# A change to a kernel

A Trainium2 kernel in raw Bass. Each change is traced through the code before it is run; then its result is given, and at the end why.

## The inputs

From the reference program:

~~~python
D_MODEL = 1024
BATCH = 1
SEQ = 512
DEPTH = 1
HG_HEADS = 4
HG_KDIM = 128
HG_VDIM = 128
HG_WIDTH = HG_HEADS * HG_VDIM
HG_FDIM = HG_HEADS * HG_KDIM
HG_CHUNK = 64
ATT_HEADS = 4
ATT_HEAD_DIM = 128
ATT_WIDTH = ATT_HEADS * ATT_HEAD_DIM
IDX_HEADS = 8
IDX_DIM = 64
INDEX_TOPK_MAX = 256
QUERY_BLOCK = 128
D_MIX = HG_WIDTH + ATT_WIDTH
ROPE_THETA = 500000.0
ROPE_FRACTION = 4
D_FF = -(-8 * D_MODEL // (3 * 256)) * 256
N_MOD = 6
EPS = 1e-6
IN_SIZES = (HG_FDIM, HG_FDIM, HG_WIDTH, HG_WIDTH,
            ATT_WIDTH, ATT_WIDTH, ATT_WIDTH,
            IDX_HEADS * IDX_DIM, IDX_DIM, IDX_HEADS)
D_IN = sum(IN_SIZES)
kernel_name = "hymba_hgrn2_dsa_block"
_drawn_inputs = setup_inputs
def setup_inputs(seed: int = 0) -> dict:
    key = jax.random.key(seed)
    ks = jax.random.split(key, 20)
    nrm = lambda k, shape, s: jax.random.normal(k, shape, jnp.float32) * s
    gain = lambda k, shape: 1.0 + 0.02 * jax.random.normal(k, shape, jnp.float32)
    x = nrm(ks[0], (BATCH, SEQ, D_MODEL), 1.0)
    c = nrm(ks[1], (BATCH, D_MODEL), 1.0)
    positions = (jnp.arange(SEQ, dtype=jnp.int32)[None, :]
                 + jax.random.randint(ks[2], (BATCH, 1), 0, 4096, dtype=jnp.int32))
    return {
        "x": x,
        "c": c,
        "positions": positions,
        "w_ada": nrm(ks[3], (DEPTH, D_MODEL, N_MOD * D_MODEL), 0.5 * D_MODEL ** -0.5),
        "b_ada": nrm(ks[4], (DEPTH, N_MOD * D_MODEL), 0.01),
        "norm_pre_mix": gain(ks[5], (DEPTH, D_MODEL)),
        "norm_post_mix": gain(ks[6], (DEPTH, D_MODEL)),
        "norm_pre_ffn": gain(ks[7], (DEPTH, D_MODEL)),
        "norm_post_ffn": gain(ks[8], (DEPTH, D_MODEL)),
        "w_in": nrm(ks[9], (DEPTH, D_MODEL, D_IN), D_MODEL ** -0.5),
        "hgrn_lower_bound": nrm(ks[10], (DEPTH + 1, HG_FDIM), 1.0),
        "hgrn_out_norm": gain(ks[11], (DEPTH, HG_WIDTH)),
        "idx_k_norm_w": gain(ks[12], (DEPTH, IDX_DIM)),
        "idx_k_norm_b": nrm(ks[13], (DEPTH, IDX_DIM), 0.02),
        "w_out": nrm(ks[14], (DEPTH, D_MIX, D_MODEL), D_MIX ** -0.5),
        "w_ffn_in": nrm(ks[15], (DEPTH, D_MODEL, 2 * D_FF), D_MODEL ** -0.5),
        "w_ffn_out": nrm(ks[16], (DEPTH, D_FF, D_MODEL), D_FF ** -0.5),
    }
def setup_inputs(seed=0):
    import zlib
    import numpy as np
    out = dict(_drawn_inputs(seed))
    spreads = {}
    factors = {'b_ada': 3.092,
     'norm_pre_mix': 4.832,
     'norm_post_mix': 8.0,
     'norm_pre_ffn': 22.583,
     'norm_post_ffn': 35.699,
     'hgrn_out_norm': 8.0,
     'idx_k_norm_w': 8.0,
     'idx_k_norm_b': 8.0}
    for name, (base, spread) in spreads.items():
        noise = np.random.default_rng([zlib.crc32(name.encode()), seed]).standard_normal(out[name].shape)
        drawn = base * np.exp(spread * noise) if base else spread * noise
        out[name] = __import__('jax').numpy.asarray(drawn.astype(out[name].dtype))
    for name, factor in factors.items():
        out[name] = (out[name] * factor).astype(out[name].dtype)
    return out
~~~

## The kernel

This version passes the check below. Parts that the changes do not touch are left out, as marked.

~~~python
from contextlib import ExitStack
import numpy as np
import concourse.bass as bass
from concourse import mybir
P = 128
D_MODEL = 1024
SEQ = 512
HG_HEADS = 4
ATT_HEADS = 4
HEAD = 128
IDX_HEADS = 8
IDX_DIM = 64
TOPK = min(256, SEQ // 4)
D_FF = -(-8 * D_MODEL // (3 * 256)) * 256
ROPE_THETA = 500000.0
EPS = 1e-6
KT = D_MODEL // P
TT = SEQ // P
FT = D_FF // P
COL_Q, COL_F, COL_I, COL_G = 0, 512, 1024, 1536
COL_AQ, COL_AK, COL_AV, COL_IQ, COL_IK = 2048, 2560, 3072, 3584, 4096
IK_COLS = IDX_DIM + IDX_HEADS
D_IN = COL_IK + IK_COLS
G_IDX, G_HG, G_ATT, G_OUT, G_FIN, G_FOUT = 0, 5, 21, 33, 41, 85
N_GROUPS = G_FOUT + FT
U_HG, U_ATT, U_OUT, U_FIN, U_FOUT = (1, 1, 1, 2), (5, 5, 5), (9, 9, 9, 6), (11, 11, 11, 8), (22, 22, 22, 19)
ADA_COLS = 512
START_ADA, HG_ADA = KT, 2 * HG_HEADS
LEVELS = 10
ROUNDS = TOPK // 8
NEG = -1e30
TAKEN = -3e38
C_BADA, C_PRE_MIX, C_POST_MIX, C_PRE_FFN, C_POST_FFN, C_ONORM, C_LB = 0, 48, 56, 64, 72, 80, 84
N_PRM = 92
def build(nc, x, c, positions, w_ada, b_ada, norm_pre_mix, norm_post_mix, norm_pre_ffn, norm_post_ffn, w_in,
          hgrn_lower_bound, hgrn_out_norm, idx_k_norm_w, idx_k_norm_b, w_out, w_ffn_in, w_ffn_out, rope_const, out):
    f32, f32r, u32, i32 = mybir.dt.float32, mybir.dt.float32r, mybir.dt.uint32, mybir.dt.int32
    ALU, ACT = mybir.AluOpType, mybir.ActivationFunctionType
    ds = bass.ds
    ctx = ExitStack()
    with ctx:
        def sb(name, cols, dt=f32, parts=P):
            return ctx.enter_context(nc.sbuf_tensor(name, [parts, cols], dt))
        def sem(name):
            return ctx.enter_context(nc.semaphore(name))
# ... lines 46 to 51 left out
        res = sb("res", 5376)
        score = sb("score", 1152)
        bias = sb("bias", 1280)
        rope = sb("rope", 2048)
        adaw = sb("adaw", 4 * ADA_COLS)
        ada_rows = sb("ada_rows", ADA_COLS)
        silu_pad = sb("silu_pad", KT * 32)
        row_sel = sb("row_sel", 4)
        gate_ffn = sb("gate_ffn", D_MODEL)
        masks = sb("masks", 5 * P)
        ident = sb("ident", P)
        ones = sb("ones", P)
        dup = sb("dup", P)
        swap_head = sb("swap_head", 32, parts=32)
        swap_idx = sb("swap_idx", P)
        prm_rows = sb("prm_rows", P)
        c_rows = sb("c_rows", P, parts=KT)
        prm = sb("prm", N_PRM)
        rc = sb("rc", 4)
        knorm = sb("knorm", 2)
# ... lines 72 to 81 left out
        mx, nmx, rs, ri = sb("mx", TT), sb("nmx", TT), sb("rs", TT), sb("ri", TT)
        def part(t, at, n=SEQ):
            return t[:, at:at + n]
        f_, q_sig, q_raw, g_sig, g_raw, q_f, k_b, tot, i_t, i_tok, o_sq, o_rstd, o_n = (
            part(act, n * SEQ) for n in range(13))
        att_hg = act[:, 13 * SEQ:13 * SEQ + 2560]
        at_diag = att_hg.rearrange("p (c x) -> p c x", x=SEQ + P)[:, :, 0:P]
# ... lines 89 to 93 left out
        ang = [part(act, 7168 + SEQ * n) for n in range(4)]
        pos_i = part(act, 9216)
        pos, turn_fix = part(act, 5120), part(act, 5632)
        f_w, g_w = part(act, 9216), part(act, 9728)
        xr = part(res, 0, TT * D_MODEL)
        iq = part(res, 0, 2048)
        ik, ikw, r_tmp = part(res, 2048), part(res, 2560), part(res, 3072)
        relu = [part(res, 3584), part(res, 4096)]
        r_tmp2 = part(res, 4608)
        pt = part(res, 0, 2048)
        aq, ak, av, av_tok = part(res, 2048), part(res, 2560), part(res, 3072), part(res, 3584)
        p_off = [4096, 4224, 4480, 4864]
        probs = [part(res, p_off[t], P * (t + 1)) for t in range(TT)]
        gate_mix = part(score, 0, 1024)
        s_off = [None, 0, 256, 640]
        b_off = [0, 128, 384, 768]
        sc_t = [None] + [part(score, s_off[t], P * (t + 1)) for t in range(1, TT)]
        bias_t = [part(bias, b_off[t], P * (t + 1)) for t in range(TT)]
        cos_h, sin_h, cos_i, sin_i = (part(rope, n * SEQ) for n in range(4))
# ... lines 113 to 115 left out
        ps = [ctx.enter_context(nc.psum_tensor(f"ps{b}", [P, SEQ], f32)) for b in range(8)]
# ... lines 117 to 125 left out
        ada_used, mod_ok, scale_ok = sem("ada_used"), sem("mod_ok"), sem("scale_ok")
# ... lines 127 to 130 left out
        ang_step, sin_ok = sem("ang_step"), sem("sin_ok")
# ... lines 132 to 134 left out
        idx_swap, idx_t, idx_ok = sem("idx_swap"), sem("idx_t"), sem("idx_ok")
        ikm_mm, ikc_ok, iksq_ok, ikv_mm, ikln, ikr_ok = (sem(n) for n in (
            "ikm_mm", "ikc_ok", "iksq_ok", "ikv_mm", "ikln", "ikr_ok"))
        ikn_step, ikn_ok, ikd_mm, ik_ok, wt_mm, wt_ok = (sem(n) for n in (
            "ikn_step", "ikn_ok", "ikd_mm", "ik_ok", "wt_mm", "wt_ok"))
        sc_mm, sc_relu, sc_acc, causal_ok = sem("sc_mm"), sem("sc_relu"), sem("sc_acc"), sem("causal_ok")
        top_max, top_rep, bias_ok = sem("top_max"), sem("top_rep"), sem("bias_ok")
        f_sig, f_ok, hp_ok, q_ok, i_raw, iv_mm, iv_ok, g_ok = (sem(n) for n in (
            "f_sig", "f_ok", "hp_ok", "q_ok", "i_raw", "iv_mm", "iv_ok", "g_ok"))
        outer_out = sem("outer_out")
        lvl_ready, lvl_mm, lvl_out, tot_ok = sem("lvl_ready"), sem("lvl_mm"), sem("lvl_out"), sem("tot_ok")
        o_mm, osq_ok, oss_mm, oln_ok, ors_ok, on_ok, hg_out = (sem(n) for n in (
            "o_mm", "osq_ok", "oss_mm", "oln_ok", "ors_ok", "on_ok", "hg_out"))
        a_raw, a_swap, a_t, a_rope, v_mm, v_ok = (sem(n) for n in ("a_raw", "a_swap", "a_t", "a_rope", "v_mm", "v_ok"))
        lg_mm, lg_ok, nm_ok, exp_ok, ri_ok, p_ok, pt_mm, pt_ok, pv_mm, att_out = (sem(n) for n in (
            "lg_mm", "lg_ok", "nm_ok", "exp_ok", "ri_ok", "p_ok", "pt_mm", "pt_ok", "pv_mm", "att_out"))
        raw_taken, tile_done, yb_ok = sem("raw_taken"), sem("tile_done"), sem("yb_ok")
        gc_ok, diag_ok, gate_mm, gate_ok = sem("gc_ok"), sem("diag_ok"), sem("gate_mm"), sem("gate_ok")
        xs_hi, xs_ok = sem("xs_hi"), sem("xs_ok")
# ... lines 154 to 159 left out
        def idx_slot(n):
            return (n + 3) % 4, (1 if n == 4 else 0)
        @block.sync
        def _(sp):
            def wait_apart(s, value):
                sp.wait_ge(s, value)
                sp.sem_inc(sp_waits, 1)
# ... lines 167 to 176 left out
            for k in range(START_ADA):
                if k >= len(start_slot):
                    sp.wait_ge(ada_used, k - len(start_slot) + 1)
                sp.dma_start(start_slot[k % len(start_slot)],
                             w_ada[0][k * P:(k + 1) * P, 0:4 * ADA_COLS]).then_inc(start_loaded[k], 16)
# ... lines 182 to 185 left out
            def load_cols(src, col, n, slot):
                sp.dma_start(w_raw[slot][:, 0:KT * n].rearrange("p (k n) -> p k n", k=KT),
                             src[0].rearrange("(k p) n -> p k n", p=P)[:, :, ds(col, n)]).then_inc(w_loaded[slot], 16)
            def load_rows(src, k, slot):
                sp.dma_start(w_raw[slot][:, :], src[0][ds(k * P, P), :]).then_inc(w_loaded[slot], 16)
# ... lines 191 to 195 left out
            def load_hg(h, j):
                wait_apart(lo_ok, h * 4 + (j + 2))
                load_cols(w_in, h * P + hg_cols[j], P, j)
            def load_att(h, j):
                wait_apart(lo_ok, h * 3 + (G_ATT - 2 + j))
                load_cols(w_in, h * P + (COL_AQ, COL_AK, COL_AV)[j], P, j)
            def load_out(k):
                sp.wait_ge(lo_ok, G_OUT - 2 + min(k, 2) if k < 4 else G_OUT - 3 + k)
                load_rows(w_out, k, k % 4)
            def ada_half(half, at, n):
                return w_ada[0].rearrange("(k p) n -> p k n", p=P)[:, 4 * half:4 * half + 4, ds(at, n)]
            def load_gates_ada(h, half):
                wait_apart(ada_used, h * 2 + (START_ADA + half))
                slot = adaw[:, :].rearrange("p (k n) -> p k n", k=4)
                for n, col in enumerate((16, 40)):
                    sp.dma_start(slot[:, :, n * 2 * P:(n + 1) * 2 * P],
                                 ada_half(half, h * 2 * P + col * P, 2 * P)).then_inc(ada_loaded, 16)
            def load_norm_ada(h, half):
                if half == 0:
                    sp.wait_ge(ada_used, START_ADA + HG_ADA + (2 * h - 1 if h else 0))
                elif h == 0:
                    sp.wait_ge(o_mm, HG_HEADS)
                else:
                    sp.wait_ge(ada_used, START_ADA + HG_ADA + 2 * h)
                slot, done = ((adaw[:, :], ada_loaded), (ada_late, late_loaded))[half]
                sp.dma_start(slot.rearrange("p (k n) -> p k n", k=4),
                             ada_half(half, (24 + 4 * h) * P, ADA_COLS)).then_inc(done, 16)
# ... lines 223 to 282 left out
        def _(pool):
            steps = [0]
            def step(ins):
                steps[0] += 1
                ins.then_inc(const_step, 1)
                pool.wait_ge(const_step, steps[0])
            step(pool.memset(ones[:, :], 1.0))
            step(pool.memset(eps[:, :], EPS))
            step(pool.affine_select(out=ident[:, :], in_=ones[:, :], compare_op=ALU.is_equal, fill=0.0, base=0,
                                    pattern=[[-1, P]], channel_multiplier=1))
            step(pool.memset(silu_pad[:, :], 0.0))
            step(pool.memset(row_sel[:, :], 0.0))
            step(pool.affine_select(out=row_sel[:, :], in_=row_sel[:, :], compare_op=ALU.not_equal, fill=1.0, base=0,
                                    pattern=[[-32, 4]], channel_multiplier=1))
            for half in range(2):
                step(pool.tensor_copy(dup[0:IDX_DIM, half * IDX_DIM:(half + 1) * IDX_DIM],
                                      ident[0:IDX_DIM, 0:IDX_DIM]))
            step(pool.memset(swap_head[:, :], 0.0))
            for lo in range(2):
                step(pool.affine_select(out=swap_head[:, 16 * lo:16 * lo + 16], in_=swap_head[:, 16 * lo:16 * lo + 16],
                                        compare_op=ALU.not_equal, fill=1.0, base=0 if lo else -16,
                                        pattern=[[-1, 16]], channel_multiplier=1))
            step(pool.memset(swap_idx[:, :], 0.0))
            for lo in range(2):
                v = swap_idx[:, :].rearrange("p (b n) -> p b n", b=2)[:, :, 8 * lo:8 * lo + 8]
                step(pool.affine_select(out=v, in_=v, compare_op=ALU.not_equal, fill=1.0, base=0 if lo else -8,
                                        pattern=[[-IDX_DIM, 2], [-1, 8]], channel_multiplier=1))
            step(pool.memset(bias_t[0], 0.0))
            step(pool.affine_select(out=bias_t[0], in_=bias_t[0], compare_op=ALU.is_ge, fill=NEG, base=0,
                                    pattern=[[-1, P]], channel_multiplier=1))
            pool.memset(top8[:, :], 0.0).then_inc(consts, 1)
            def level_mask(n):
                h, nb = 1 << n, P >> (n + 1)
                m = masks[:, n * P:(n + 1) * P]
                v = m.rearrange("p (b two h) -> p b two h", b=nb, two=2)
                step(pool.memset(m, 1.0))
                step(pool.memset(v[:, :, 0, :], 0.0))
                step(pool.affine_select(out=m, in_=m, compare_op=ALU.is_ge, fill=0.0, base=0,
                                        pattern=[[-2 * h, nb], [0, 2 * h]], channel_multiplier=1))
                step(pool.affine_select(out=m, in_=m, compare_op=ALU.is_ge, fill=0.0, base=h - 1,
                                        pattern=[[2 * h, nb], [0, 2 * h]], channel_multiplier=-1))
            for m in range(5):
                level_mask(m)
            pool.sem_inc(masks_ok, 1)
        @block.scalar
        def _(sc):
            def split_hi(slot, use, free, n=1024):
                sc.wait_ge(w_loaded[slot], use * 16 + 16)
                if free is not None:
                    sc.wait_ge(group_done, free)
                sc.activation(w_hi[slot][:, 0:n], w_raw[slot][:, 0:n], ACT.Copy).then_inc(hi_ok, 1)
            sc.wait_ge(c_mm, 1)
            sc.wait_ge(const_step, 4)
            sc.activation(silu_pad[:, :].rearrange("p (k m) -> p k m", k=KT)[:, :, 0], ps[6][:, 0:KT],
                          ACT.Silu).then_inc(silu_ok, 1)
            def row_stats(seen, t):
                n = TT * seen + t
                if seen:
                    sc.wait_ge(res_ok, 2 * (t + 1))
                    sc.wait_ge(ysq_ok, 2 * min(t + 2, TT))
                else:
                    sc.wait_ge(x_loaded[t], 16)
# ... lines 345 to 353 left out
            def norm_hi(seen, shift_at, scale_cols):
                for k in range(0, KT, 2):
                    n = KT * seen + k
                    sc.wait_ge(xt_mm, n + 2)
                    if k >= 4:
                        sc.wait_ge(hlo_ok, n - 2)
                    sc.activation(h32[(k + 1) % 4], ps[k + 1][:, :], ACT.Identity, scale=scale_cols[:, k + 1:k + 2],
                                  bias=mod[:, shift_at + k + 1:shift_at + k + 2]).then_inc(h32_odd, 1)
                    sc.wait_ge(h32_even, n // 2 + 1)
                    sc.activation(h_hi[:, k * SEQ:(k + 1) * SEQ], h32[k % 4], ACT.Copy).then_inc(hhi_ok, 1)
                    sc.wait_ge(h32_odd, n // 2 + 1)
                    sc.activation(h_hi[:, (k + 1) * SEQ:(k + 2) * SEQ], h32[(k + 1) % 4], ACT.Copy).then_inc(hhi_ok, 1)
            nc.scalar.preload_act_table_set("natural_log_exp_and_others")
            sc.wait_ge(const_step, 2)
            for t in range(TT):
                row_stats(0, t)
            def sines(n):
                sc.wait_ge(ang_step, (12, 14, 25, 27)[n])
                sc.activation((cos_i, sin_i, cos_h, sin_h)[n], ang[(2, 3, 0, 1)[n]], ACT.Sin).then_inc(sin_ok, 1)
            split_hi(3, 0, None)
            split_hi(0, 0, None)
            sc.wait_ge(scale_ok, 1)
            norm_hi(0, 0, scale_mix)
            for n in range(5):
                rows = IK_COLS if n == 4 else P
                sc.wait_ge(group_done, n + 1)
                sc.activation(ikw[0:rows, :] if n == 4 else iq[:, n * SEQ:(n + 1) * SEQ], ps[n % 2][0:rows, :],
                              ACT.Copy).then_inc(acc_free[n % 2], 1)
                if n < 3:
                    slot, use = idx_slot(n + 2)
# ... lines 384 to 397 left out
            def hg_f(hh):
                sc.wait_ge(group_done, hh * 4 + (G_HG + 1))
                if not (isinstance(hh, int) and hh == 0):
                    sc.wait_ge(raw_taken, hh)
                sc.activation(f_, ps[1][:, :], ACT.Sigmoid).then_inc(f_sig, 1)
                split_hi(2, hh + U_HG[2], hh * 4 + 4)
            def hg_q(hh):
                sc.wait_ge(group_done, hh * 4 + (G_HG + 2))
                sc.activation(q_sig, ps[0][:, :], ACT.Sigmoid)
                sc.activation(q_raw, ps[0][:, :], ACT.Copy).then_inc(q_ok, 1)
                split_hi(3, hh + U_HG[3], hh * 4 + 5)
            def hg_i(hh):
                sc.wait_ge(group_done, hh * 4 + (G_HG + 3))
                sc.activation(i_t, ps[1][:, :], ACT.Copy).then_inc(i_raw, 1)
                split_hi(0, hh + (U_HG[0] + 1), hh * 4 + 6)
            def hg_g(hh):
                sc.wait_ge(group_done, hh * 4 + (G_HG + 4))
                sc.activation(g_sig, ps[0][:, :], ACT.Sigmoid)
                sc.activation(g_raw, ps[0][:, :], ACT.Copy).then_inc(g_ok, 1)
                split_hi(1, hh + (U_HG[1] + 1), hh * 4 + 7)
            def level_32(h):
                sc.wait_ge(lvl_mm, h * LEVELS + 7)
                sc.wait_ge(lvl_out, h * 6 + 6)
                pv = ps[2][:, :].rearrange("p (c t) -> p c t", c=TT)
                sc.activation(at_diag[0:32, :, 32:64], pv[0:32, :, 32:64], ACT.Copy)
                sc.activation(at_diag[64:96, :, 96:128], pv[64:96, :, 96:128], ACT.Copy).then_inc(outer_out, 1)
            def level_64(h):
                sc.wait_ge(lvl_mm, h * LEVELS + 8)
                pv = ps[3][:, :].rearrange("p (c t) -> p c t", c=TT)
                sc.activation(at_diag[0:64, :, 64:128], pv[0:64, :, 64:128], ACT.Copy).then_inc(outer_out, 1)
            def outer_levels(h):
                sc.wait_ge(lvl_mm, h * LEVELS + 9)
                sc.activation(att_hg[:, P:2 * P], ps[2][:, 0:P], ACT.Copy)
                sc.activation(att_hg[:, 2 * SEQ + 3 * P:3 * SEQ], ps[2][:, P:2 * P], ACT.Copy).then_inc(outer_out, 1)
                sc.wait_ge(lvl_mm, h * LEVELS + 10)
                sc.activation(att_hg[:, 0:2 * SEQ].rearrange("p (c t) -> p c t", c=2)[:, :, 2 * P:4 * P],
                              ps[3][:, :].rearrange("p (c t) -> p c t", c=2), ACT.Copy).then_inc(outer_out, 1)
            def att_raw(h, js=(0, 1, 2)):
                for j, dst in ((j, (aq, ak, av)[j]) for j in js):
                    sc.wait_ge(group_done, h * 3 + (G_ATT + j + 1))
                    sc.activation(dst, ps[(1, 0, 1)[j]][:, :], ACT.Copy).then_inc(a_raw, 1)
                    if j == 0:
                        split_hi(2, h + U_ATT[2], h * 3 + 21)
                    else:
                        split_hi(j - 1, h + (U_ATT[j - 1] + 1), h * 3 + (G_ATT + j))
            def ada_out(bank, done, before):
                sc.wait_ge(ada_used, done)
                if before is not None:
                    sc.wait_ge(ada_sum, before)
                sc.activation(ada_rows[:, :], ps[bank][:, :], ACT.Copy).then_inc(rows_ok, 1)
            def hg_body(h, last):
                sc.wait_ge(iv_mm, h + 1)
                sc.activation(i_tok, ps[6][:, :], ACT.Copy).then_inc(iv_ok, 1)
                if last:
                    att_raw(0, (0,))
                    ada_out(5, h * 2 + (START_ADA + 2), h)
                    level_32(h)
                    att_raw(0, (1,))
                else:
                    hg_f(h + 1)
                    hg_q(h + 1)
                    ada_out(5, h * 2 + (START_ADA + 2), h)
                    level_32(h)
                    hg_i(h + 1)
                level_64(h)
                outer_levels(h)
                sc.wait_ge(o_mm, h + 1)
                sc.activation(o_sq, ps[7][:, :], ACT.Square).then_inc(osq_ok, 1)
                if last:
                    att_raw(0, (2,))
                else:
                    hg_g(h + 1)
                nc.scalar.preload_act_table_set("natural_log_exp_and_others")
                sc.wait_ge(oss_mm, h + 1)
                sc.activation(o_rstd, ps[4][:, :], ACT.Ln, scale=1.0 / HEAD, bias=eps[:, :]).then_inc(oln_ok, 1)
                sc.wait_ge(oln_ok, h + 1)
                sc.activation(o_rstd, o_rstd, ACT.Exp, scale=-0.5).then_inc(ors_ok, 1)
# ... lines 475 to 481 left out
            sc.wait_ge(ikd_mm, 1)
            sc.activation(ik, ps[6][:, :], ACT.Copy).then_inc(ik_ok, 1)
            hg_i(0)
            hg_g(0)
            n = 0
            for t in range(1, TT):
                for h in range(IDX_HEADS):
                    sc.wait_ge(sc_mm, n + 1)
                    if n >= 2:
                        sc.wait_ge(sc_acc, n - 1)
                    sc.activation(relu[n % 2][:, 0:P * (t + 1)], ps[2 + n % 4][:, 0:P * (t + 1)],
                                  ACT.Relu).then_inc(sc_relu, 1)
                    n += 1
            with sc.Fori(0, HG_HEADS - 1) as h:
                hg_body(h, False)
            hg_body(HG_HEADS - 1, True)
            def split_x_hi(k):
                tile_k = slice(k * SEQ, (k + 1) * SEQ)
                sc.activation(h_hi[:, tile_k], mix[:, tile_k], ACT.Copy).then_inc(xs_hi, 1)
            def att_body(h, last):
                if last:
                    for k in range(4):
                        split_x_hi(k)
                        if k in (1, 2):
                            split_hi(1 + k, U_OUT[1 + k], G_OUT)
                sc.wait_ge(v_mm, h + 1)
                sc.activation(av_tok, ps[6][:, :], ACT.Copy).then_inc(v_ok, 1)
                def put_pt(t):
                    sc.wait_ge(pt_mm, h * 4 + (t + 1))
                    sc.activation(pt.rearrange("p (s t) -> p s t", s=TT)[:, 0:t + 1, t * P:(t + 1) * P],
                                  ps[4 + t % 2][:, 0:P * (t + 1)].rearrange("p (s t) -> p s t", s=t + 1),
                                  ACT.Copy).then_inc(pt_ok, 1)
                for t in range(TT):
                    sc.wait_ge(nm_ok, h * 4 + (t + 1))
# ... lines 516 to 529 left out
            for n in range(4):
                sc.wait_ge(gate_mm, 4 * n + 4)
                dst = (gate_mix if n < 2 else gate_ffn)[:, (n % 2) * SEQ:(n % 2 + 1) * SEQ]
                sc.activation(dst, ps[(2, 3, 4, 6)[n]][:, :], ACT.Copy).then_inc(gate_ok, 1)
            with sc.Fori(1, ATT_HEADS - 1) as h:
                att_body(h, False)
# ... lines 536 to 589 left out
        def _(ve):
            V = nc.vector
            def wait_apart(s, value):
                ve.wait_ge(s, value)
                ve.sem_inc(ve_waits, 1)
            def split_lo(g, slot, n=1024):
                ve.wait_ge(hi_ok, g + 1)
                V.tensor_tensor(w_lo[slot][:, 0:n], w_raw[slot][:, 0:n], w_hi[slot][:, 0:n].bitcast(f32),
                                ALU.subtract).then_inc(lo_ok, 1)
            def split_x_lo(k):
                ve.wait_ge(xs_hi, k + 1)
                part_k = slice(k * SEQ, (k + 1) * SEQ)
                V.tensor_tensor(h_lo[:, part_k], mix[:, part_k], h_hi[:, part_k].bitcast(f32),
                                ALU.subtract).then_inc(xs_ok, 1)
# ... lines 604 to 608 left out
            def astep(ins):
                steps[0] += 1
                ins.then_inc(ang_step, 1)
                ve.wait_ge(ang_step, steps[0])
            def norm_rows(seen, t):
                ve.wait_ge(rstd_ok, TT * seen + t + 1)
                V.tensor_scalar(xn[:, t * D_MODEL:(t + 1) * D_MODEL], xr[:, t * D_MODEL:(t + 1) * D_MODEL],
                                rstd[:, t:t + 1], None, ALU.mult).then_inc(xn_ok, 1)
# ... lines 617 to 634 left out
                def lo(k):
                    ve.wait_ge(hhi_ok, KT * seen + k + 1)
                    V.tensor_tensor(h_lo[:, k * SEQ:(k + 1) * SEQ], h32[k % 4],
                                    h_hi[:, k * SEQ:(k + 1) * SEQ].bitcast(f32), ALU.subtract).then_inc(hlo_ok, 1)
# ... lines 639 to 679 left out
            def rotate(dst, partner, cos, sin, n, t1, t2):
                V.tensor_tensor(t1, dst, cos, ALU.mult)
                V.tensor_tensor(t2, partner, sin, ALU.mult).then_inc(idx_t, 1)
                ve.wait_ge(idx_t, n + 1)
                V.tensor_tensor(dst, t1, t2, ALU.add).then_inc(idx_ok, 1)
# ... lines 685 to 713 left out
            for t in range(1, TT):
                for h in range(IDX_HEADS):
# ... lines 716 to 718 left out
                    if h == 0:
                        V.tensor_scalar(sc_t[t], r, w, None, ALU.mult).then_inc(sc_acc, 1)
                    else:
                        ve.wait_ge(sc_acc, n)
# ... lines 723 to 733 left out
            def head_tail(h):
                V.tensor_copy(hp_out[:, :], hg_par[:, ds(h * 3 + 2, 1)]).then_inc(hp_ok, 1)
                ve.wait_ge(ors_ok, h + 1)
                V.tensor_tensor(o_n, ps[7][:, :], o_rstd, ALU.mult).then_inc(on_ok, 1)
                ve.wait_ge(on_ok, h + 1)
                ve.wait_ge(hp_ok, h * 2 + (2 if isinstance(h, int) and h == HG_HEADS - 1 else 3))
                V.scalar_tensor_tensor(out=mix[:, ds(h * SEQ, SEQ)], in0=o_n, scalar=hp_out[:, :], in1=g_w,
                                       op0=ALU.mult, op1=ALU.mult).then_inc(hg_out, 1)
                ve.wait_ge(hg_out, h + 1)
            def hg_body(h):
                def find_eight(n):
                    t = n % 3 + 1
                    if not (isinstance(h, int) and h == 0 and n < 3):
                        wait_apart(top_rep, h * 12 + (n - 2))
                    V.max(top8[:, 8 * (t - 1):8 * t], sc_t[t]).then_inc(top_max, 1)
                def take_eight(n):
                    t = n % 3 + 1
                    wait_apart(top_max, h * 12 + (n + 1))
                    V.match_replace(out=sc_t[t], in_to_replace=top8[:, 8 * (t - 1):8 * t], in_values=sc_t[t],
                                    imm_value=TAKEN).then_inc(top_rep, 1)
                V.tensor_copy(hp[:, :], hg_par[:, ds(h * 3, 2)]).then_inc(hp_ok, 1)
                ve.wait_ge(f_sig, h + 1)
                ve.wait_ge(hp_ok, 1 if isinstance(h, int) and h == 0 else h * 2)
                V.tensor_scalar(f_w, f_, hp[:, 0:1], hp[:, 1:2], ALU.mult, ALU.add).then_inc(f_ok, 1)
                ve.wait_ge(f_ok, h + 1)
# ... lines 759 to 764 left out
                for st in range(LEVELS):
                    half = 0 if st == 0 else 1 << (st - 1)
                    ve.wait_ge(lvl_mm, h * LEVELS + (st + 1))
                    if st == 0:
                        V.tensor_tensor(q_f, q_f, f_w, ALU.mult).then_inc(lvl_ready, 1)
                    elif st < LEVELS - 1:
                        nb = SEQ // (2 * half)
# ... lines 772 to 777 left out
                                        tv[:, :, 0:1].to_broadcast([P, nb, half]), ALU.mult)
                        V.tensor_tensor(kv[:, :, 0, :], kv[:, :, 0, :],
                                        tv[:, :, 1:2].to_broadcast([P, nb, half]), ALU.mult).then_inc(lvl_ready, 1)
                        nxt = tot[:, t_off:t_off + nb]
                        V.tensor_tensor(nxt, tv[:, :, 0], tv[:, :, 1], ALU.mult).then_inc(tot_ok, 1)
                        src, t_off = nxt, t_off + nb
                    rounds = ((0,), (), (1,), (2, 3), (4,), (5, 6), (7,), (8, 9), (10,), (11,))[st]
                    for n in rounds:
                        find_eight(n)
                    pv = ps[2 + st % 2][:, :].rearrange("p (c t) -> p c t", c=TT)
                    if st == 0:
                        V.tensor_tensor(at_diag, pv, ident[:, None, :].to_broadcast([P, TT, P]),
                                        ALU.mult).then_inc(lvl_out, 1)
                    elif st < 6:
                        m = masks[:, None, (st - 1) * P:st * P].bitcast(u32).to_broadcast([P, TT, P])
                        wait_apart(lvl_out, h * 6 + st)
                        V.copy_predicated(at_diag, m, pv).then_inc(lvl_out, 1)
                    if st == 1:
                        if not (isinstance(h, int) and h == 0):
                            head_tail(h - 1)
                        ve.wait_ge(g_ok, h + 1)
                        V.tensor_tensor(g_w, g_raw, g_sig, ALU.mult).then_inc(raw_taken, 1)
                    if st == 8:
                        ve.wait_ge(ada_sum, h + 1)
                        V.tensor_tensor(mod[:, ds(h * 2 + 16, 2)], ps[5][:, 0:2], prm[:, ds(h * 2 + 16, 2)], ALU.add)
                        V.tensor_tensor(mod[:, ds(h * 2 + 40, 2)], ps[5][:, 2:4], prm[:, ds(h * 2 + 40, 2)],
# ... lines 804 to 816 left out
            def adaln_set(h):
                ve.wait_ge(ada_sum, h + (HG_HEADS + 1))
                V.tensor_tensor(mod[:, ds(h * 4 + 24, 4)], ps[6][:, 0:4], prm[:, ds(h * 4 + 24, 4)],
                                ALU.add).then_inc(mod_ok, 1)
            def att_body(h, first, last):
# ... lines 822 to 839 left out
                def normalise(t):
                    ve.wait_ge(exp_ok, h * 4 + (t + 1))
                    V.reciprocal(ri[:, t:t + 1], rs[:, t:t + 1]).then_inc(ri_ok, 1)
                    ve.wait_ge(ri_ok, h * 4 + (t + 1))
                    V.tensor_scalar(probs[t], probs[t], ri[:, t:t + 1], None, ALU.mult).then_inc(p_ok, 1)
                for t in range(TT):
                    wait_apart(lg_mm, h * 4 + (t + 1))
# ... lines 847 to 911 left out
            def swiglu(i, v):
                ve.wait_ge(silu_done[v], i + 1)
                ve.wait_ge(group_done, i * 4 + (G_FIN + 2 * v + 2))
                V.tensor_tensor(act[:, ds(i * 2 * SEQ + v * SEQ, SEQ)], silu_g[v], ps[2 * v + 1][:, :],
                                ALU.mult).then_inc(act_ok[v], 1)
# ... lines 917 to 921 left out
            def split_act(k, slot):
                at = slice(slot * SEQ, (slot + 1) * SEQ)
                if isinstance(k, int) and k < 4:
                    ve.wait_ge(h_free, k + 1)
                else:
                    ve.wait_ge(group_done, k + (G_FOUT - 3))
                V.tensor_copy(h_hi[:, at], act[:, ds(k * SEQ, SEQ)]).then_inc(xs_hi, 1)
                ve.wait_ge(xs_hi, k + (KT + 1))
                V.tensor_tensor(h_lo[:, at], act[:, ds(k * SEQ, SEQ)], h_hi[:, at].bitcast(f32),
                                ALU.subtract).then_inc(xs_ok, 1)
# ... lines 932 to 956 left out
        def _(te):
            mm = nc.tensor.matmul
            def feature_step(k, slot, bank, rows=P, freeing=False):
                wh = w_hi[slot][:, k * rows:(k + 1) * rows]
                wl = w_lo[slot][:, k * rows:(k + 1) * rows]
                hh, hl = h_hi[:, k * SEQ:(k + 1) * SEQ], h_lo[:, k * SEQ:(k + 1) * SEQ]
                for n, (a, b) in enumerate(((wh, hh), (wh, hl), (wl, hh))):
                    last = mm(ps[bank][0:rows, :], a, b, start=(k == 0 and n == 0), stop=(k == KT - 1 and n == 2))
                if k == KT - 1:
                    last.then_inc(group_done, 1)
                elif freeing:
                    last.then_inc(h_free, 1)
            def feature_group(g, slot, bank, rows=P, h_count=None, freeing=False):
                te.wait_ge(lo_ok, g + 1)
                for k in range(KT):
                    if h_count is not None:
                        te.wait_ge(hlo_ok, h_count + k + 1)
                    feature_step(k, slot, bank, rows, freeing and k < 4)
            def row_tile(slot, x_slot, t, first=False, last_one=False):
                at = x_slot * SEQ + t * P
                xh, xl = h_hi[:, at:at + P], h_lo[:, at:at + P]
                for b in range(2):
                    wh, wl = (w[slot][:, b * SEQ:(b + 1) * SEQ] for w in (w_hi, w_lo))
                    for n, (a, w) in enumerate(((xh, wh), (xh, wl), (xl, wh))):
                        last = mm(ps[2 * t + b][:, :], a, w, start=(first and n == 0), stop=(last_one and n == 2))
                return last
            def row_group(g, slot, x_slot, count, first=False):
                te.wait_ge(lo_ok, g + 1)
                te.wait_ge(xs_ok, count)
                for t in range(TT):
                    last = row_tile(slot, x_slot, t, first)
                last.then_inc(group_done, 1)
            def last_rows(g0, slots, x_slots, count):
                for t in range(TT):
                    for n in range(4):
                        if t == 0:
                            te.wait_ge(lo_ok, g0 + n + 1)
                            te.wait_ge(xs_ok, count + n + 1)
                        last = row_tile(slots[n], x_slots[n], t, last_one=(n == 3))
                        if t == TT - 1:
                            last.then_inc(group_done, 1)
                        elif n == 3:
                            last.then_inc(tile_done, 1)
# ... lines 1000 to 1006 left out
            def transpose_tile(k, t):
                return nc.tensor.transpose(ps[k][:, t * P:(t + 1) * P],
                                           xn[:, t * D_MODEL + k * P:t * D_MODEL + (k + 1) * P], ident[:, :])
            def ada_mm(bank, strip, k, w, first, last_one):
                return mm(ps[bank][strip * 32:(strip + 1) * 32, :], silu_pad[:, k * 32:(k + 1) * 32], w, start=first,
                          stop=last_one)
            def ada_half(bank, half, w):
                for strip in range(4):
                    last = ada_mm(bank, strip, 4 * half + strip, w[:, strip * ADA_COLS:(strip + 1) * ADA_COLS],
                                  half == 0, half == 1)
                last.then_inc(ada_used, 1)
# ... lines 1018 to 1023 left out
            for k in range(START_ADA):
                te.wait_ge(start_loaded[k], 16)
                w = start_slot[k % len(start_slot)]
                for strip in range(4):
                    last = ada_mm(7, strip, k, w[:, strip * ADA_COLS:(strip + 1) * ADA_COLS], k == 0,
                                  k == START_ADA - 1)
                last.then_inc(ada_used, 1)
            te.wait_ge(start_rows, 1)
            for r in range(4):
# ... lines 1033 to 1039 left out
            def idx_partner(n):
                te.wait_ge(acc_free[n % 2], n // 2 + 1)
                if n:
                    te.wait_ge(idx_ok, n)
                mm(ps[6][:, :], swap_idx[:, :], iq[:, n * SEQ:(n + 1) * SEQ], start=True,
                   stop=True).then_inc(idx_swap, 1)
            for n in range(5):
                if n >= 2:
# ... lines 1048 to 1051 left out
            def hg_project(hh, start, end):
                for j, k in ((s // KT, s % KT) for s in range(start, end)):
                    if k == 0:
                        te.wait_ge(lo_ok, hh * 4 + (G_HG + j + 1))
                        if j >= 2:
                            te.wait_ge((f_sig, q_ok)[j - 2], hh + 1)
                        elif isinstance(hh, int) and hh == 0:
                            te.wait_ge(acc_free[1 - j], 2 + j)
                        else:
                            te.wait_ge((i_raw, g_ok)[j], hh)
                    feature_step(k, j, 1 - j % 2)
            def att_project(h, start, end):
                for j, k in ((s // KT, s % KT) for s in range(start, end)):
                    if k == 0:
                        te.wait_ge(lo_ok, h * 3 + (G_ATT + j + 1))
                        if isinstance(h, int) and h == 0:
                            te.wait_ge((i_raw, g_ok, a_raw)[j], (HG_HEADS, HG_HEADS, 1)[j])
                        elif j != 1:
                            te.wait_ge(a_raw, h * 3 + j // 2)
                    feature_step(k, j, 1 - j % 2)
            def ada_sums(bank):
                for c in range(4):
                    last = mm(ps[bank][:, c:c + 1], ada_rows[:, c * P:(c + 1) * P], ones[:, 0:1], start=True, stop=True)
                last.then_inc(ada_sum, 1)
# ... lines 1076 to 1081 left out
            te.wait_ge(idx_ok, 4)
            mm(ps[6][kd, :], ones[kd, kd], ikw[kd, :], start=True, stop=True).then_inc(ikm_mm, 1)
            hg_project(0, 0, 8)
            te.wait_ge(iksq_ok, 1)
            te.wait_ge(ikc_ok, 1)
            mm(ps[6][kd, :], ones[kd, kd], relu[0][kd, :], start=True, stop=True).then_inc(ikv_mm, 1)
            hg_project(0, 8, 16)
            te.wait_ge(ikn_ok, 1)
            mm(ps[6][kd, :], swap_idx[kd, kd], r_tmp[kd, :], start=True, stop=True).then_inc(idx_swap, 1)
            hg_project(0, 16, 20)
            te.wait_ge(idx_ok, 5)
            mm(ps[6][:, :], dup[kd, :], r_tmp[kd, :], start=True, stop=True).then_inc(ikd_mm, 1)
            hg_project(0, 20, 32)
            te.wait_ge(ik_ok, 1)
            n = 0
            for t in range(1, TT):
                for h in range(IDX_HEADS):
# ... lines 1099 to 1101 left out
                    mm(ps[2 + n % 4][:, 0:P * (t + 1)], iq[rows, (h // 2) * SEQ + t * P:(h // 2) * SEQ + (t + 1) * P],
                       ik[rows, 0:P * (t + 1)], start=True, stop=True).then_inc(sc_mm, 1)
                    n += 1
            te.wait_ge(sc_relu, 24)
            def hg_body(h, last_head):
                def level(st):
                    te.wait_ge(lvl_ready, h * LEVELS + (st + 1))
                    if 2 <= st < 8:
                        te.wait_ge(lvl_out, h * 6 + (st - 1))
                    elif st >= 8:
                        te.wait_ge(outer_out, h * 4 + (st - 7))
                    bank = ps[2 + st % 2]
                    if st < 8:
                        for t in range(TT):
                            tt = slice(t * P, (t + 1) * P)
                            last = mm(bank[:, tt], k_b[:, tt], q_f[:, tt], start=True, stop=True)
                    elif st == 8:
                        for b in range(2):
                            last = mm(bank[:, b * P:(b + 1) * P], k_b[:, 2 * b * P:(2 * b + 1) * P],
                                      q_f[:, (2 * b + 1) * P:(2 * b + 2) * P], start=True, stop=True)
                    else:
                        for b in range(2):
                            last = mm(bank[:, b * 2 * P:(b + 1) * 2 * P], k_b[:, b * P:(b + 1) * P],
                                      q_f[:, 2 * P:4 * P], start=True, stop=True)
                    last.then_inc(lvl_mm, 1)
                def project(n):
                    if last_head:
                        att_project(0, n * 24 // 32, (n + 3 if n < 27 else n + 2) * 24 // 32)
                    else:
                        hg_project(h + 1, n, n + 3 if n < 27 else n + 2)
                te.wait_ge(i_raw, h + 1)
                for t in range(TT):
                    last = nc.tensor.transpose(ps[6][:, t * P:(t + 1) * P], i_t[:, t * P:(t + 1) * P], ident[:, :])
                last.then_inc(iv_mm, 1)
                project(0)
                for st in range(8):
                    level(st)
                    if st in (1, 3):
                        te.wait_ge(ada_loaded, h * 64 + (32 if st == 1 else 64))
                        if st == 1:
                            te.wait_ge(mod_ok, h + 1)
                        ada_half(5, st // 2, adaw)
                    elif st == 7:
                        te.wait_ge(rows_ok, h + 1)
                        ada_sums(5)
                    project(3 + 3 * st)
                level(8)
                project(27)
                level(9)
                project(29)
                te.wait_ge(iv_ok, h + 1)
                te.wait_ge(lvl_out, h * 6 + 6)
                te.wait_ge(outer_out, h * 4 + 4)
                for s in range(TT):
                    last = mm(ps[7][:, s * P:SEQ], i_tok[:, s * P:(s + 1) * P],
                              att_hg[:, s * SEQ + s * P:(s + 1) * SEQ], start=(s == 0), stop=(s == TT - 1))
                last.then_inc(o_mm, 1)
                if last_head:
                    att_project(0, 23, 24)
                else:
                    hg_project(h + 1, 31, 32)
                te.wait_ge(osq_ok, h + 1)
                mm(ps[4][:, :], ones[:, :], o_sq, start=True, stop=True).then_inc(oss_mm, 1)
            with te.Fori(0, HG_HEADS - 1) as h:
                hg_body(h, False)
            hg_body(HG_HEADS - 1, True)
            def att_body(h, first, last):
                def partner(n, src):
                    te.wait_ge(a_raw, h * 3 + (n + 1))
                    if n:
                        te.wait_ge(a_rope, h * 2 + n)
                    te.sem_inc(te_waits, 1)
                    mm(ps[6][0:32, :], swap_head[:, :], src[0:32, :], start=True, stop=True).then_inc(a_swap, 1)
                def logits(t):
                    if t >= 2:
                        te.wait_ge(lg_ok, h * 4 + (t - 1))
                    mm(ps[2 + t % 2][:, 0:P * (t + 1)], aq[:, t * P:(t + 1) * P], ak[:, 0:P * (t + 1)], start=True,
                       stop=True).then_inc(lg_mm, 1)
                def fill(start, end):
                    if not last:
                        att_project(h + 1, start, end)
                def out_fill(k):
                    if last:
                        te.wait_ge(lo_ok, G_OUT + k + 1)
                        te.wait_ge(xs_ok, k + 1)
                        row_tile(k, k, 0, first=(k == 0))
# ... lines 1188 to 1237 left out
            for n in range(16):
                mm(ps[(2, 3, 4, 6)[n // 4]][:, (n % 4) * P:(n % 4 + 1) * P], ones[:, :], diag[:, n * P:(n + 1) * P],
                   start=True, stop=True).then_inc(gate_mm, 1)
            with te.Fori(1, ATT_HEADS - 1) as h:
                att_body(h, False, False)
# ... lines 1243 to 1263 left out
            def fin_pass(i, first, last=False):
                for u in range(4):
                    if not first:
                        te.wait_ge(act_ok[u // 2], i)
                    feature_group(i * 4 + (G_FIN + u), u, u, h_count=KT if first and u == 0 else None,
                                  freeing=last and u == 3)
# ... lines 1270 to 1290 left out
_INS = ["x", "c", "positions", "w_ada", "b_ada", "norm_pre_mix", "norm_post_mix", "norm_pre_ffn", "norm_post_ffn",
        "w_in", "hgrn_lower_bound", "hgrn_out_norm", "idx_k_norm_w", "idx_k_norm_b", "w_out", "w_ffn_in", "w_ffn_out"]
def rope_constants():
    rc = np.zeros((P, 4), np.float32)
    rc[:, 1] = rc[:, 3] = 1.0
    for at, dim in ((0, HEAD), (2, IDX_DIM)):
        half = dim // 8
        freq = (np.float32(ROPE_THETA) ** (-np.arange(half, dtype=np.float32) / np.float32(half))).astype(np.float32)
        for start in range(0, P, dim):
            for j in range(half):
                rc[start + j, at:at + 2] = freq[j], -1.0
                rc[start + half + j, at:at + 2] = freq[j], 1.0
    return rc
def kernel(**inputs):
# ... lines 1305 to 1310 left out
    for name, a in given.items():
        arrays[f"in_{name}"] = a
        args.append(nc.dram_tensor(f"in_{name}", a.shape, mybir.dt.from_np(a.dtype), kind="ExternalInput").ap())
    out = nc.dram_tensor("out_0", (1, SEQ, D_MODEL), mybir.dt.float32, kind="ExternalOutput").ap()
# ... lines 1315 to 1318 left out
~~~

## The check

Each version is built for the chip and then run in the instruction-level simulator with its race detector on. The run must end, and the outputs must be finite and agree with the reference within bounds. A version can fail by a data race, a semaphore race, a deadlock, NaN or inf, wrong values, a read of memory that it has not written, or a refusal by the build. The simulator fills memory that was never written with NaN and refuses most reads of bytes that still belong to an earlier tile.

## Change 1, to the kernel above

~~~diff
--- before.py
+++ after.py
@@ -59,6 +59,7 @@
         row_sel = sb("row_sel", 4)
         gate_ffn = sb("gate_ffn", D_MODEL)
         masks = sb("masks", 5 * P)
+        block_masks = sb("block_masks", 6 * 32)
         ident = sb("ident", P)
         ones = sb("ones", P)
         dup = sb("dup", P)
@@ -100,6 +101,7 @@
         ik, ikw, r_tmp = part(res, 2048), part(res, 2560), part(res, 3072)
         relu = [part(res, 3584), part(res, 4096)]
         r_tmp2 = part(res, 4608)
+        blk = part(res, 5120, P)
         pt = part(res, 0, 2048)
         aq, ak, av, av_tok = part(res, 2048), part(res, 2560), part(res, 3072), part(res, 3584)
         p_off = [4096, 4224, 4480, 4864]
@@ -141,7 +143,7 @@
         top_max, top_rep, bias_ok = sem("top_max"), sem("top_rep"), sem("bias_ok")
         f_sig, f_ok, hp_ok, q_ok, i_raw, iv_mm, iv_ok, g_ok = (sem(n) for n in (
             "f_sig", "f_ok", "hp_ok", "q_ok", "i_raw", "iv_mm", "iv_ok", "g_ok"))
-        outer_out = sem("outer_out")
+        outer_out, blk_out, at_zero = sem("outer_out"), sem("blk_out"), sem("at_zero")
         lvl_ready, lvl_mm, lvl_out, tot_ok = sem("lvl_ready"), sem("lvl_mm"), sem("lvl_out"), sem("tot_ok")
         o_mm, osq_ok, oss_mm, oln_ok, ors_ok, on_ok, hg_out = (sem(n) for n in (
             "o_mm", "osq_ok", "oss_mm", "oln_ok", "ors_ok", "on_ok", "hg_out"))
@@ -323,7 +325,15 @@
                                         pattern=[[2 * h, nb], [0, 2 * h]], channel_multiplier=-1))
             for m in range(5):
                 level_mask(m)
+            for j in range(4):
+                rows = slice(32 * j, 32 * j + 32)
+                step(pool.tensor_copy(block_masks[rows, 0:32], ident[rows, rows]))
+                step(pool.tensor_copy(block_masks[rows, 32:192].rearrange("p (m c) -> p m c", m=5),
+                                      masks[rows, :].rearrange("p (m c) -> p m c", m=5)[:, :, rows]))
             pool.sem_inc(masks_ok, 1)
+            pool.wait_ge(ada_used, START_ADA)
+            pool.wait_ge(sin_ok, 4)
+            pool.memset(at_diag, 0.0).then_inc(at_zero, 1)
         @block.scalar
         def _(sc):
             def split_hi(slot, use, free, n=1024):
@@ -417,14 +427,19 @@
                 split_hi(1, hh + (U_HG[1] + 1), hh * 4 + 7)
             def level_32(h):
                 sc.wait_ge(lvl_mm, h * LEVELS + 7)
+                pv = ps[2][:, 0:P].rearrange("p (c t) -> p c t", c=TT)
+                sc.activation(at_diag[0:32, :, 32:64], pv[0:32, :, :], ACT.Copy)
+                sc.activation(at_diag[64:96, :, 96:128], pv[64:96, :, :], ACT.Copy).then_inc(outer_out, 1)
                 sc.wait_ge(lvl_out, h * 6 + 6)
-                pv = ps[2][:, :].rearrange("p (c t) -> p c t", c=TT)
-                sc.activation(at_diag[0:32, :, 32:64], pv[0:32, :, 32:64], ACT.Copy)
-                sc.activation(at_diag[64:96, :, 96:128], pv[64:96, :, 96:128], ACT.Copy).then_inc(outer_out, 1)
+                bv = blk.rearrange("p (c t) -> p c t", c=TT)
+                for j in range(4):
+                    rows = slice(32 * j, 32 * j + 32)
+                    last_copy = sc.activation(at_diag[rows, :, rows], bv[rows, :, :], ACT.Copy)
+                last_copy.then_inc(blk_out, 1)
             def level_64(h):
                 sc.wait_ge(lvl_mm, h * LEVELS + 8)
-                pv = ps[3][:, :].rearrange("p (c t) -> p c t", c=TT)
-                sc.activation(at_diag[0:64, :, 64:128], pv[0:64, :, 64:128], ACT.Copy).then_inc(outer_out, 1)
+                pv = ps[3][:, 0:2 * P].rearrange("p (c t) -> p c t", c=TT)
+                sc.activation(at_diag[0:64, :, 64:128], pv[0:64, :, :], ACT.Copy).then_inc(outer_out, 1)
             def outer_levels(h):
                 sc.wait_ge(lvl_mm, h * LEVELS + 9)
                 sc.activation(att_hg[:, P:2 * P], ps[2][:, 0:P], ACT.Copy)
@@ -492,6 +507,7 @@
                     sc.activation(relu[n % 2][:, 0:P * (t + 1)], ps[2 + n % 4][:, 0:P * (t + 1)],
                                   ACT.Relu).then_inc(sc_relu, 1)
                     n += 1
+            sc.wait_ge(at_zero, 1)
             with sc.Fori(0, HG_HEADS - 1) as h:
                 hg_body(h, False)
             hg_body(HG_HEADS - 1, True)
@@ -784,14 +800,16 @@
                     rounds = ((0,), (), (1,), (2, 3), (4,), (5, 6), (7,), (8, 9), (10,), (11,))[st]
                     for n in rounds:
                         find_eight(n)
-                    pv = ps[2 + st % 2][:, :].rearrange("p (c t) -> p c t", c=TT)
+                    pv = ps[2 + st % 2][:, 0:P].rearrange("p (c t) -> p c t", c=TT)
+                    bv = blk.rearrange("p (c t) -> p c t", c=TT)
+                    m = block_masks[:, None, min(st, 5) * 32:(min(st, 5) + 1) * 32]
                     if st == 0:
-                        V.tensor_tensor(at_diag, pv, ident[:, None, :].to_broadcast([P, TT, P]),
-                                        ALU.mult).then_inc(lvl_out, 1)
+                        if not (isinstance(h, int) and h == 0):
+                            ve.wait_ge(blk_out, h)
+                        V.tensor_tensor(bv, pv, m.to_broadcast([P, TT, 32]), ALU.mult).then_inc(lvl_out, 1)
                     elif st < 6:
-                        m = masks[:, None, (st - 1) * P:st * P].bitcast(u32).to_broadcast([P, TT, P])
                         wait_apart(lvl_out, h * 6 + st)
-                        V.copy_predicated(at_diag, m, pv).then_inc(lvl_out, 1)
+                        V.copy_predicated(bv, m.bitcast(u32).to_broadcast([P, TT, 32]), pv).then_inc(lvl_out, 1)
                     if st == 1:
                         if not (isinstance(h, int) and h == 0):
                             head_tail(h - 1)
@@ -1111,10 +1129,17 @@
                     elif st >= 8:
                         te.wait_ge(outer_out, h * 4 + (st - 7))
                     bank = ps[2 + st % 2]
-                    if st < 8:
+                    if st < 7:
+                        ahead = 32 if st == 6 else 0
                         for t in range(TT):
-                            tt = slice(t * P, (t + 1) * P)
-                            last = mm(bank[:, tt], k_b[:, tt], q_f[:, tt], start=True, stop=True)
+                            for j in (0, 2) if st == 6 else range(4):
+                                at = t * P + 32 * j
+                                last = mm(bank[32 * j:32 * j + 32, t * 32:(t + 1) * 32], k_b[:, at:at + 32],
+                                          q_f[:, at + ahead:at + ahead + 32], start=True, stop=True)
+                    elif st == 7:
+                        for t in range(TT):
+                            last = mm(bank[0:64, t * 64:(t + 1) * 64], k_b[:, t * P:t * P + 64],
+                                      q_f[:, t * P + 64:(t + 1) * P], start=True, stop=True)
                     elif st == 8:
                         for b in range(2):
                             last = mm(bank[:, b * P:(b + 1) * P], k_b[:, 2 * b * P:(2 * b + 1) * P],
@@ -1152,6 +1177,7 @@
                 te.wait_ge(iv_ok, h + 1)
                 te.wait_ge(lvl_out, h * 6 + 6)
                 te.wait_ge(outer_out, h * 4 + 4)
+                te.wait_ge(blk_out, h + 1)
                 for s in range(TT):
                     last = mm(ps[7][:, s * P:SEQ], i_tok[:, s * P:(s + 1) * P],
                               att_hg[:, s * SEQ + s * P:(s + 1) * SEQ], start=(s == 0), stop=(s == TT - 1))
~~~

### Trace

1. The hunks, in order.
 - SBUF: adds `block_masks`, 192 fp32 columns.
 - `blk` aliases `res` 5120..5248.
 - Semaphores: adds `blk_out` and `at_zero`.
 - Pool: eight stepped copies into `block_masks` before `masks_ok`, then waits on `ada_used` and `sin_ok`, and a memset of `at_diag`.
 - Scalar `level_32`: reads `ps[2][:, 0:128]`, increments `outer_out`, then waits `lvl_out` and copies four blocks of `blk` into `at_diag`. `level_64`: reads `ps[3][:, 0:256]`.
 - Scalar: waits `at_zero` before the head loop.
 - Vector: stages 0 to 5 write `blk` instead of `at_diag`, with a `blk_out` wait at stage 0.
 - Tensor: stages 0 to 6 become 32x32 products, stage 7 becomes 64x64. One more wait precedes the `ps[7]` product.

2. `block_masks` contents. Pool copies `ident[rows, rows]` to columns 0:32 and, for five masks, columns 32j..32j+32 to 32:192 (5*32 = 160). For j=3 rows are 96..127 and source columns 96..127 of each mask. Partitions are the same on both sides. Every copy is stepped, so each waits for its predecessor, which covers the GpSimd warning that consecutive Pool instructions are no barrier between cores. Stage st picks block `min(st,5)`: st=0 gives identity, st=1 gives mask level 0, st=5 gives level 4. The old code used `masks[(st-1)*P]`, the same level. Level 4 has h=16 and period 32, so every mask 0 to 4 is confined to diagonal 32-blocks.

3. Is `block_masks` complete before Vector's stage 0? `pool.sem_inc(masks_ok, 1)` follows the last stepped copy. Vector's wait on `masks_ok` is not among the printed lines; the printed stage 1 to 5 branch contains no such wait, so it stands in a left-out line, whose exact place cannot be read. Nothing printed puts it later than stage 0.

4. Products, t=0. Stage 0: j=0 writes partitions 0..31, columns 0..31 from `k_b` 0..31 and `q_f` 0..31; j=3 writes partitions 96..127 from columns 96..127. For t=3, j=2, `at` = 384+64 = 448, output columns 96..127. All 128 partitions x 128 columns are written before `ps[2][:, 0:P]` is read. Stage 6: j=0 takes k 0..31 and q 32..63; j=2 takes k 64..95 and q 96..127. The readers take partitions 0:32 and 64:96 only, and store at columns 32:64 and 96:128. Stage 7: k 0..63 by q 64..127 into partitions 0..63, columns 64t..64t+63, read as 0:64, stored at 64:128. Each matches the old slice.

5. Legality and flags. Output start partitions are 0, 32, 64, 96 with M=32, K=128: the column tiling that the Trainium skill describes in its TensorE page, where the output's start partition sets the column tile. `ada_mm` has the same operand form. Each product has `start=True`; the PSUM page says this clears bits in the bank and quadrant, not data, and nothing accumulates here, so t=1 does not harm t=0. Matmuls start and complete in program order, so `lvl_mm` on the last one covers all sixteen.

6. Bank reuse. Stage 2 rewrites `ps[2]` after `lvl_out` h*6+1, incremented by Vector's read of stage 0. Stage 6 waits for h*6+5 (stage 4's read), stage 7 for h*6+6 (stage 5's read). Stage 8 waits `outer_out` h*4+1, now incremented before the `blk` copies. Is it premature? It comes on the second activation reading `ps[2]`; the later copies read `blk` in SBUF only. Scalar reading `ps[2]` without the former `lvl_out` 6 wait: Vector may still be in stage 5, but that reads `ps[3]`; its stage 4 read of `ps[2]` ended before TensorE's stage 6. No shared bank.

7. `blk` over heads. Head 0: stage 0 writes all of `blk`; stage 1 waits `lvl_out` 1, stage 5 waits 5; Scalar copies after 6 and raises `blk_out` to 1. Head 1: Vector waits `blk_out` 1 before overwriting, then `lvl_out` 7..11, Scalar waits 12. Head 3: waits 3, Scalar after 24, `blk_out` 4. Scalar's part for head h-1 needs only Vector work of that head and earlier, so no cycle.

8. Aliases of `blk`. `r_tmp2` ends at 5120; `relu` ends at 4608. `probs[3]` spans 4864..5376 and overlaps. Attention writes it after a product counted by `lg_mm`, issued after TensorE's last `hg_body`, which waits `blk_out` 4. The overlap is ordered whichever engine writes. `res` has 5376 columns, so 5248 is in bounds.

9. `at_diag` coverage. Chunks start at 0, 640, 1280, 1920 of `att_hg`. Scalar writes diagonal blocks, (0,1), (2,3) and rows 0..63 by columns 64..127. The remaining blocks (1,0), (2,0), (2,1), (3,0), (3,1), (3,2) must be zero and come from the memset. Do outer copies touch them? They cover 128..256, 1408..1536, 256..512 and 768..1024; none hits 0..128, 640..768, 1280..1408 or 1920..2048. The zeros survive all four heads.

10. Does the memset clobber live data? `at_diag` lies in `act` columns 6656..8704, overlapping `ang` from 7168. `sin_ok` 4 is reached after all four Sin reads; the last two wait `ang_step` 25 and 27, and each astep completes in turn, so earlier Vector writes are done. `ada_used` 8 covers the reads of the start slots. `xn` and `h32` have left-out placements; the definitions do not show them in this range. Scalar ops before the last Sin are complete in FIFO order, including `norm_hi(0)` if the left-out calls follow it.

11. Can `at_zero` deadlock? Pool needs `sin_ok` 4 from Scalar before its head loop. The Sin calls are left out, but `ang` shares bytes with `att_hg`, which the old hg stages overwrite, so all four must precede that loop. `ada_used` 8 comes from TensorE's start loop. No cycle appears.

12. Old `at_diag` against new writers. Scalar now writes blocks before `lvl_out` 6, but Vector no longer touches `at_diag`. The previous head's TensorE read is over because Scalar waited `o_mm` h+1 (h'=h+1). The new read waits `outer_out` h*4+4 and `blk_out` h+1, covering every block. TensorE inherits the memset's order through Scalar's `at_zero` wait.

13. Neighbours. Vector's new wait follows the `V.max` of `find_eight(0)`, so it stands alone. TensorE's `blk_out` wait makes a run of four waits; its value h+1 is already formed for `iv_ok`. Growth is 768 bytes per partition and the full total cannot be formed.

14. Weighing: no printed line gives a fault. The riskiest new access is Pool's memset over `ang`, closed by `pool.wait_ge(sin_ok, 4)` and Scalar's `sc.wait_ge(at_zero, 1)`. Residual doubt lies in the left-out `masks_ok` wait, the aliases in `act` and the space total. The forecast is a pass.

Verdict before the run: it passes the check (chance of passing: 82 in 100).

### Result

The version passed the check. It also gave the right result on a Trainium2 chip.

## Why change 1 passed

A near version failed with a data race:

~~~text
RaceCondition: Single-core race (core 0)
WRITE(act) without proper synchronization with prior op WRITE(act) which is Pool instruction #51, but this WRITE is only synchronized with Pool instructions through #22.
Prior Instruction I-510 :  PL Memset wait:S[ada_used]>=8 out=[dt.float32@act_set+6656:[[11264, 128], [640, 4], [1, 128]]] mode=Const constant=0  update:S[at_zero]++1
[cut]
~~~

From that version to this one:

~~~diff
--- before.py
+++ after.py
@@ -333,4 +333,5 @@
             pool.sem_inc(masks_ok, 1)
             pool.wait_ge(ada_used, START_ADA)
+            pool.wait_ge(sin_ok, 4)
             pool.memset(at_diag, 0.0).then_inc(at_zero, 1)
         @block.scalar
~~~

The change could most easily have broken at Pool's new `pool.memset(at_diag, 0.0)`. `at_diag` is four 128-column pieces of `act`, starting at 6656, 7296, 7936 and 8576. `ang[0]`, `ang[1]` and `ang[2]` occupy 7168..8704, so three pieces lie inside the angle buffers.

`pool.wait_ge(sin_ok, 4)` keeps it right. The Sin activations wait `ang_step` 12, 14, 25 and 27, and each `astep` waits for its own increment. Four Sin completions therefore put the angle writes and the Sin reads before the memset. `sc.wait_ge(at_zero, 1)` then orders it before the head loop's copies.

The near version lacks only the `sin_ok` wait. Its message names the memset as the prior write, with the matching pattern at 6656 and step 640, held only by `ada_used>=8`. It says a later write to `act` was synchronised with Pool only through #22, while the memset is #51. The later writer is cut off. It is likely an angle write on Vector: the head loop's Scalar copies wait for `at_zero`. `ada_used` counts TensorE's start products and says nothing about angles.

The deciding rule comes from the message and the Trainium skill's architecture page: engines run in parallel and are ordered only by semaphores. The near version was not run on a chip.

The trace in hindsight. The forecast was right. Step 10 decided it: it found `at_diag` over `ang` and closed it with `sin_ok` 4; the near version's race fits that finding. Steps 12 and 14 closed the other end with `at_zero`.

Step 3 leaned on an unprinted `masks_ok` wait, step 10 on unseen placements of `xn` and `h32`, step 11 on unprinted Sin calls, and step 13 left the space total open. The pass settles that the build has room, that no deadlock arises, and that the simulator sees no race from those placements. The chip run gave the right result, which supports the 32-row output tiles of step 5.

To carry over. When a change adds an early clear of an aliased buffer on another engine, check that it waits for the last reader and writer of every earlier name on those bytes, and that later users wait for the clear; a semaphore that counts a different buffer's users and says nothing about these does not suffice.
